# A change to a kernel

A Trainium2 kernel in raw Bass. Each change is traced through the code before it is run; then its result is given, and at the end why.

## The inputs

From the reference program:

~~~python
D_MODEL = 1024
BATCH = 1
SEQ = 256
DEPTH = 2
N_A_LAYERS = DEPTH // 2
N_B_LAYERS = DEPTH - N_A_LAYERS
D_SSM = D_MODEL
SSM_GROUP = 16
N_GROUPS = D_SSM // SSM_GROUP
STATE = 64
N_HEADS = 16
HEAD_DIM = 64
D_ATT = N_HEADS * HEAD_DIM
D_FF = 2816
CONV_W = 3
Q_BLOCK = 128
EPS = 1e-6
DT_MIN = 1e-3
DT_MAX = 1e-1
N_HEADS_A = 16
N_KV_A = 4
HEAD_DIM_A = 64
WINDOW = 128
N_HEADS_B = 8
KEY_DIM_B = 128
VAL_DIM_B = 128
CONV_K = 4
CHUNK = 64
NUM_BUCKETS = 32
MAX_DISTANCE = 128
DN_ALPHA = (2 * DEPTH) ** 0.25
DN_BETA = (8 * DEPTH) ** -0.25
LN_EPS = 1e-5
NORM_EPS = 1e-6
NEG_INF = -1e30
Q_A = N_HEADS_A * HEAD_DIM_A
KV_W = N_KV_A * HEAD_DIM_A
QK_B = N_HEADS_B * KEY_DIM_B
V_B = N_HEADS_B * VAL_DIM_B
CONV_CH = 2 * QK_B + V_B
SPLIT_SIZES = (Q_A, KV_W, KV_W, CONV_CH, N_HEADS_B, N_HEADS_B, V_B, 2 * D_MODEL)
N_IN = sum(SPLIT_SIZES)
SPLIT_POINTS = tuple(int(s) for s in np.cumsum(SPLIT_SIZES)[:-1])
_drawn_inputs = setup_inputs
def setup_inputs(seed=0):
    out = dict(first_inputs(seed))
    for name, value in second_inputs(seed + 1).items():
        if name != "x":
            out[name + "_2"] = value
    return out
def setup_inputs(seed=0):
    import zlib
    import numpy as np
    out = dict(_drawn_inputs(seed))
    spreads = {}
    factors = {'norm_mix': 5.139,
     'norm_ffn': 2.668,
     'norm_kv': 5.112,
     'norm_final': 2.723,
     'ssm_a_re': 8.0,
     'ssm_b_re': 3.231,
     'ssm_b_im': 3.204,
     'ssm_c_re': 3.255,
     'ssm_c_im': 3.207,
     'ffn_conv_b': 7.917,
     'dn_norm_g_2': 6.942,
     'sinks_2': 8.0,
     'rel_bias_2': 3.131}
    for name, (base, spread) in spreads.items():
        noise = np.random.default_rng([zlib.crc32(name.encode()), seed]).standard_normal(out[name].shape)
        drawn = base * np.exp(spread * noise) if base else spread * noise
        out[name] = __import__('jax').numpy.asarray(drawn.astype(out[name].dtype))
    for name, factor in factors.items():
        out[name] = (out[name] * factor).astype(out[name].dtype)
    return out
~~~

## The kernel

This version passes the check below. Parts that the changes do not touch are left out, as marked.

~~~python
import math
from contextlib import ExitStack
import numpy as np
import concourse.bass as bass
from concourse import mybir
F32 = mybir.dt.float32
F32R = mybir.dt.float32r
ALU = mybir.AluOpType
ACT = mybir.ActivationFunctionType
AX_X = mybir.AxisListType.X
P = 128
SEQ = 256
D = 1024
KT = D // P
TT = SEQ // P
D_FF = 2816
FT = D_FF // P
DEPTH = 2
EPS = 1e-6
LN_EPS = 1e-5
NORM_EPS = 1e-6
ALPHA = (2 * DEPTH) ** 0.25
# ... lines 23 to 39 left out
PK, PN = 4, 512
RAW, SPL = 2, 3
TRP = 4
MERGED = range(1, 10)
# ... lines 44 to 49 left out
CONV_COLS = CONV_T // 4
SIDE = CONV_COLS + 3
C_ID, C_LE, C_GE, C_GT, C_ONE = (i * P for i in range(5))
# ... lines 53 to 97 left out
def plan():
    panels, gemms = [], {}
    def add(name, w, index, ktiles, columns):
        cols = []
        for c0, c1 in columns:
            ps = []
# ... lines 104 to 107 left out
        gemms[name] = cols
# ... lines 109 to 112 left out
    def ffn(f, up, down, index):
        add(f"up{f}", up, index, KT, paired(D_FF))
        add(f"down{f}", down, index, FT, straight(D))
# ... lines 116 to 125 left out
    for i in range(DEPTH):
        ffn(2 + 2 * i, "ffn_w13_2", "ffn_w2_2", (i, 0))
        add(f"win{i}", "w_in_2", (i,), KT, straight(3072, 1536) + straight(1536) + straight(3072, 4624))
        for j in range(2):
            add(f"brA{i}_{j}", "w_branch_a_2", (i,), KT, straight(PN, j * PN))
        add(f"brB{i}", "w_branch_b_2", (i,), KT, straight(D))
# ... lines 132 to 138 stand in the diff
    [("ffn_conv_w", 66, 0)],
    [("ffn_conv_w", 66, 66)],
# ... lines 141 to 143 left out
def build(nc, T, out):
    panels, gemms = plan()
    n_panels = len(panels)
    es = ExitStack()
    with es:
        def sb(name, shape, dt=F32, stack=es):
            return stack.enter_context(nc.sbuf_tensor(name, shape, dt))
        sems = {}
        def sem(name):
            if name not in sems:
                sems[name] = es.enter_context(nc.semaphore(name))
            return sems[name]
        raw = sb("raw", [P, RAW, PK, PN])
        w_hi = sb("w_hi", [P, SPL, PK, PN], F32R)
        w_lo = sb("w_lo", [P, SPL, PK, PN], F32R)
# ... lines 159 to 164 left out
        xT = sb("xT", [P, KT, 2, SEQ], F32R)
        x = sb("x", [P, TT, D])
        xn = sb("xn", [P, TT, D])
# ... lines 168 to 172 left out
        mv = sb("mv", [P, TT, 2])
        nrm = sb("nrm", [P, 4, TT])
# ... lines 175 to 180 left out
        ident = const(C_ID)
        xT_hi, xT_lo = xT[:, :, 0, :], xT[:, :, 1, :]
        gb = sb("gb", [P, 2, D])
# ... lines 184 to 226 left out
        hT_hi = sb("hT_hi", [P, FT, SEQ], F32R, s2)
        hT_lo = sb("hT_lo", [P, FT, SEQ], F32R, s2)
        hbuf = sb("hbuf", [P, 2, 2, SEQ], F32, s2)
# ... lines 230 to 287 left out
        turn_banks = [es.enter_context(nc.psum_tensor(f"trp{i}", [P, 1024], F32)) for i in range(2)]
        trp = [turn_banks[i // 2][:, 512 * (i % 2):512 * (i % 2) + 512] for i in range(TRP)]
        ftab_d = nc.dram_tensor("ftab_d", (HEADS, P, P), F32, kind="Internal").ap()
        raw_loaded = [sem(f"raw_loaded{i}") for i in range(RAW)]
        hi_ready, lo_ready, panel_used = sem("hi_ready"), sem("lo_ready"), sem("panel_used")
        acc_ready = sem("acc_ready")
        acc_freed = [sem("acc_freed0"), sem("acc_freed1")]
        use, filled = {}, {}
        n_use = n_fill = 0
        def uses(name, count, gemm=None):
            nonlocal n_use, n_fill
            use[name] = n_use
            for j in range(count):
                if gemm:
                    filled[n_use] = (panel_used, gemms[gemm][j][-1] + 1)
                else:
                    n_fill += 1
                    filled[n_use] = (acc_ready, n_fill)
# ... lines 306 to 317 stand in the diff
                for _ in range(2 if j in MERGED else 1):
                    filled[n_use] = (panel_used, ps[-1] + 1)
                    n_use += 1
# ... lines 321 to 366 left out
        def side_panel(i, n):
            j, k = SIDE + n // 2, n % 2
            ps = gemms[f"win{i}"][j]
# ... lines 370 to 372 left out
        def wait_filled(eng, u):
            eng.wait_ge(*filled[u])
        def freed(u):
            return acc_freed[u % 2], 1
        tsplits = {}
# ... lines 378 to 381 left out
        for name in ["ffn0", "mix1", "kv", "ffn1", "final"]:
            tsplit_no(name)
        for i in range(DEPTH):
            for name in ["ln0", "delta", "mixed", "ln1"] + ["ln2"] * (i < DEPTH - 1):
# ... lines 386 to 391 stand in the diff
        shifted = {f"ln{j}_{i}": 3 * i + j for i in range(DEPTH) for j in range(3)}
        def gain_of(name):
            c0, c1 = cols[:, 0, :], cols[:, 1, :]
            if name.startswith("ln"):
                j, i = int(name[2]), int(name[4])
                at = (i * 3 + j) * 8
                return c0[:, 48 + at:48 + at + 8], c1[:, at:at + 8]
            at = {"mix0": 0, "mix1": 8, "ffn0": 16, "ffn1": 24, "kv": 32, "final": 96}[name]
            return c0[:, at:at + 8], None
# ... lines 401 to 411 left out
        def A4(u, f=4):
            return acc[u % 2][:, :].rearrange("p (n t) -> p n t", n=f)
# ... lines 414 to 416 left out
        def up_tiles(f, j):
            if j in MERGED:
                v = folds[:, j % 2]
            else:
                v = A4(place(f"up{f}", j))
# ... lines 422 to 427 stand in the diff
            return acc[u % 2][:, :].rearrange("p (h m) -> p h m", h=8)
# ... lines 429 to 439 left out
        class Steps:
# ... lines 441 to 445 left out
            def settle(self, but=0):
                self.eng.wait_ge(self.sem, self.n - but)
        def wait_evacuated(eng, u):
            eng.wait_ge(acc_freed[u % 2], u // 2 + 1)
        def rows_of(name):
            src = T[name]
# ... lines 452 to 455 left out
        def _(sp):
# ... lines 457 to 473 left out
            for p, (w, index, k0, kt, (c0, c1)) in enumerate(panels):
                if p >= n_panels:
                    break
                src = T[w]
                for i in index:
                    src = src[i]
                src = src[k0 * P:(k0 + kt) * P, :].rearrange("(k p) n -> p k n", p=P)
# ... lines 481 to 499 left out
                sp.wait_ge(sem("out_ready"), n + 1)
# ... lines 501 to 503 left out
        def _(pool):
            step = Steps(pool, "pool_steps")
            tt = nc.gpsimd.tensor_tensor
            ts = nc.gpsimd.tensor_scalar
            def do(ins):
                step(ins)
                step.settle()
# ... lines 511 to 519 left out
                    tt(nrm[:, 3, one], nrm[:, 0, one], nrm[:, 1, one], ALU.pow).then_inc(sem("root_ready"), 1)
# ... lines 521 to 527 left out
            for p in range(4):
                pool.wait_ge(panel_used, p + 1)
                pool.sem_inc(lo_ready, 1)
            pool.wait_ge(sem("ftab_stored"), 16)
            order = list(naturals)
            def load_gain(name):
                if name == "final":
                    pool.dma_start(gb[:, 0, :], T["norm_final"].partition_broadcast(P)).then_inc(sem("gain_in"), 32)
                else:
                    j, i = int(name[2]), int(name[4])
                    pool.dma_start(gb[:, 0, :], T["ln_g_2"][i, j].partition_broadcast(P)).then_inc(sem("gain_in"), 16)
# ... lines 539 to 545 stand in the diff
            for name in ("ffn0", "mix1", "ffn1", "final"):
                inverse_root(name)
            next_gain("final")
            for i in range(DEPTH):
                inverse_root(f"ln0_{i}")
                for c in range(PORTIONS):
                    hs, n = slice(c * PORTION, (c + 1) * PORTION), PORTIONS * i + c
                    pool.wait_ge(lo_ready, gemms[f"win{i}"][0][0] + SPL + 2 + c)
# ... lines 554 to 572 left out
        def _(act):
# ... lines 574 to 582 left out
            def split_hi(p):
                if p >= n_panels:
                    return
                act.wait_ge(raw_loaded[p % RAW], 32 * (p // RAW + 1))
                if p >= SPL:
                    act.wait_ge(panel_used, p - SPL + 1)
                kt = panels[p][3]
                A(w_hi[:, p % SPL, 0:kt, :], raw[:, p % RAW, 0:kt, :], ACT.Copy).then_inc(hi_ready, 1)
            def gemm(name, evacuate, after=None, columns=None, hold=False, inside=False):
                for j, ps in enumerate(gemms[name][:columns]):
                    for p in ps[:-1]:
                        split_hi(p + SPL)
                    evacuate(j, place(name, j))
                    if inside:
                        pass
                    elif not hold or j < len(gemms[name]) - 1:
# ... lines 599 to 604 stand in the diff
                    n = 4 * tsplits[name] + g
                    act.wait_ge(sem("turned"), n + 1)
                    tr = trp[n % TRP][:, :].rearrange("p (k t) -> p k t", k=2)
                    if gain is None:
                        A(to_hi[:, 2 * g:2 * g + 2, :], tr, ACT.Copy).then_inc(sem("xhi_ready"), 2)
                        continue
                    for k in range(2):
                        kk = 2 * g + k
                        if bias is None:
                            ins = A(to_hi[:, kk, :], tr[:, k], ACT.Copy, scale=gain[:, kk:kk + 1])
# ... lines 615 to 625 stand in the diff
                        for half, v in enumerate(bank_parts(f"up{f}", j)):
                            A(folds[:, j % 2, 2 * half:2 * half + 2], v[:, :, 1], ACT.Copy).then_inc(sem("fold_copied"), 1)
                        act.wait_ge(sem("gate_folded"), folded_no(f, j))
                    else:
                        wait_filled(act, u)
                    if f < 2:
                        for n in range(2):
                            c = 2 * j + n
                            ins = A(h[:, n], g[:, n], ACT.Identity, scale=cols[:, 2 + f, 2 * FT + c:2 * FT + c + 1],
                                    bias=cols[:, 1, 48 + f * FT + c:48 + f * FT + c + 1])
                            ins.then_inc(sem("tap_ready"), 1)
                        split_hi(gemms[f"up{f}"][j][-1] + SPL)
                        act.wait_ge(sem("conv_ready"), 2 * hn + 2)
                        A(h, h, ACT.Silu).then_inc(sem("gate_ready"), 1)
# ... lines 640 to 652 stand in the diff
            A(par[:, 2, :], acc[u % 2][:, 2 * PAIRS:3 * PAIRS], ACT.Exp).then_inc(*freed(u))
            step.settle()
            act.sem_inc(sem("par_ready"), 1)
            act.sem_inc(hi_ready, 4)
# ... lines 657 to 662 left out
            A(cols[:, 0, 0:n], acc[u % 2][:, 0:n], ACT.Copy).then_inc(*freed(u))
            wait_evacuated(act, u)
            gain, _ = gain_of("mix0")
# ... lines 666 to 692 left out
            def token_lags(half, ks):
                fs = slice(4 * half, 4 * half + 4)
                for k in ks:
                    for lag in range(Q):
                        to = u_lags[32 * lag:32 * lag + 32, 16 * half + k:16 * half + 16:4, :]
# ... lines 698 to 832 left out
            for j in range(2):
                u = use["oT"] + j
                wait_filled(act, u)
                A(xT_hi[:, 4 * j:4 * j + 4, :], A4(u), ACT.Copy).then_inc(sem("ohi_ready"), 1)
# ... lines 837 to 846 stand in the diff
                        for n in range(4):
                            c = 4 * j + n
                            A(qkT[:, c, :], A4(u)[:, n], ACT.Copy, scale=cols[:, 4 + i, 3 * CONV_T + c:3 * CONV_T + c + 1]).then_inc(sem("tap4_ready"), 1)
                    elif j < CONV_COLS + 2:
                        wait_filled(act, u)
                        c = 4 * (j - CONV_COLS)
                        A(qaT[:, c:c + 4, :], A4(u), ACT.Copy, scale=HD ** -0.5).then_inc(*freed(u))
                    else:
# ... lines 855 to 859 left out
                        A(va[:, :, :], acc[u % 2][:, 512:1024].rearrange("p (t n) -> p t n", t=TT), ACT.Copy).then_inc(*freed(u))
                def conv_silu(j, u):
                    if 1 <= j <= CONV_COLS:
                        wait_evacuated(act, u - 1)
                        c = slice(4 * j - 4, 4 * j)
                        A(qkT[:, c, :], qkT[:, c, :], ACT.Silu).then_inc(sem("qkv_ready"), 1)
# ... lines 866 to 868 left out
                def squares(n):
# ... lines 870 to 876 stand in the diff
                gemm(f"win{i}", win, conv_silu, columns=SIDE)
# ... lines 878 to 880 left out
                A(sm[:, 8], b[:, :, 0:8], ACT.Exp, scale=-1.0).then_inc(sem("beta_exp"), 1)
# ... lines 882 to 888 left out
                A(sm[:, 2], sm[:, 2], ACT.Ln, bias=1.0).then_inc(sem("dt_ln"), 1)
# ... lines 890 to 906 left out
                def gate_columns(j):
                    for t in range(TT):
                        if j < SIDE + 2:
                            to = sz[:, t, (j - SIDE) * PN:(j - SIDE + 1) * PN]
                        else:
                            g, c = divmod(j - SIDE - 2, 2)
                            to = gates[:, t, g, c * PN:(c + 1) * PN]
                        A(to, trp[2 + t][:, :], ACT.Copy).then_inc(sem("gate_columns"), 1)
                def beside(n):
                    j, last, p = side_panel(i, n)
# ... lines 917 to 993 left out
                split_hi(gemms[f"brA{i}_1"][0][0] + SPL)
                tsplit(f"delta_{i}")
                split_hi(gemms[f"brA{i}_1"][-1][-1] + SPL)
                gemm(f"brB{i}", lambda j, u: None, hold=True)
# ... lines 998 to 1008 stand in the diff
            V_ = nc.vector
            def do(ins):
                step(ins)
                step.settle()
            def split_lo(p):
                if p >= n_panels:
                    return
                dve.wait_ge(hi_ready, p + 1)
                kt = panels[p][3]
                V_.tensor_tensor(w_lo[:, p % SPL, 0:kt, :], raw[:, p % RAW, 0:kt, :], w_hi[:, p % SPL, 0:kt, :].bitcast(F32),
                                 ALU.subtract).then_inc(lo_ready, 1)
            late = []
            def gemm(name, evacuate, after=None, hold=0, columns=None, inside=False):
                last = gemms[name][:columns][-1][-1]
                for j, ps in enumerate(gemms[name][:columns]):
                    for p in ps[:-1]:
                        if p <= last - hold:
                            split_lo(p + SPL)
                    evacuate(j, place(name, j))
                    if not inside and ps[-1] <= last - hold:
                        split_lo(ps[-1] + SPL)
                    if after:
                        after(j, place(name, j))
                late.extend(range(last - hold + 1 + SPL, last + 1 + SPL))
# ... lines 1033 to 1039 left out
            def moments(t, eps, center):
                one = slice(t, t + 1)
                step.settle()
                do(V_.bn_aggr(mv[:, t, :], stat[:, t].rearrange("p c s -> p (c s)")))
                if center:
                    V_.tensor_scalar(nrm[:, 0, one], mv[:, t, 1:2], eps, None, ALU.add).then_inc(sem("var_ready"), 1)
# ... lines 1046 to 1082 stand in the diff
                    dve.wait_ge(sem("xhi_ready"), 2 * n + 2)
                    tr = trp[n % TRP][:, :].rearrange("p (k t) -> p k t", k=2)
                    ks = slice(2 * g, 2 * g + 2)
                    if gain is None:
# ... lines 1087 to 1104 stand in the diff
                        return V_.tensor_tensor(xs, xs, A2(u)[:, ts], ALU.add)
                    return V_.scalar_tensor_tensor(xs, xs, scale, A2(u)[:, ts], ALU.mult, ALU.add)
# ... lines 1107 to 1114 stand in the diff
                        return
                    dve.wait_ge(sem("first_tokens"), residuals[name] + 1)
# ... lines 1117 to 1144 stand in the diff
                        dve.wait_ge(sem("fold_copied"), 2 * n - 1)
                        V_.tensor_tensor(g, g, gs[:, :, 0], ALU.add).then_inc(sem("gate_folded"), 1)
                        dve.wait_ge(sem("fold_copied"), 2 * n)
                        ins = V_.tensor_tensor(up, up, us[:, :, 0], ALU.add)
                        if u is None:
                            ins.then_inc(sem("turn_freed"), 1)
                            dve.wait_ge(sem("turn_freed"), turns.index((f"up{f}", j)) + 1)
                        else:
                            ins.then_inc(*freed(u + 1))
                            dve.wait_ge(sem("gate_folded"), n)
                            dve.sem_inc(*freed(u))
                            wait_evacuated(dve, u + 1)
                    if f < 2:
                        for n in range(2):
                            c = 2 * j + n
                            dve.wait_ge(sem("tap_ready"), 2 * hn + 2)
# ... lines 1161 to 1164 left out
                    dve.wait_ge(sem("gate_ready"), hn + 1)
# ... lines 1166 to 1169 left out
                        ins.then_inc(*freed(u))
                def hidden(j, u):
# ... lines 1172 to 1182 stand in the diff
            V_.memset(Bm[ST:P, :, :, :, 0:GH].rearrange("p r k l h -> p (r k l) h"), 0.0).then_inc(sem("Bm_cleared"), 1)
            for t in range(TT):
# ... lines 1185 to 1188 left out
                if t == 0:
# ... lines 1190 to 1192 left out
                    dve.sem_inc(sem("mag_in"), 1)
# ... lines 1194 to 1236 left out
            def input_rows(g):
                ks = slice(8 * g, 8 * g + 8)
# ... lines 1239 to 1311 left out
            for g in range(4):
                ks = slice(8 * g, 8 * g + 8)
# ... lines 1314 to 1363 left out
                V_.scalar_tensor_tensor(spS[:, hs, :], zS[:, hs, :], 0.0, spS[:, hs, :], ALU.max, ALU.add).then_inc(sem("sp_ready"), 1)
            def remainders(i):
# ... lines 1366 to 1372 stand in the diff
            late_splits()
            for i in range(4, 8):
# ... lines 1375 to 1387 left out
            for j in range(2):
                u = use["oT"] + j
                dve.wait_ge(sem("ohi_ready"), j + 1)
                V_.tensor_tensor(xT_lo[:, 4 * j:4 * j + 4, :], A4(u), xT_hi[:, 4 * j:4 * j + 4, :].bitcast(F32), ALU.subtract).then_inc(*freed(u))
            late_splits()
            gemm("o", add_to_x("o", "ffn1", EPS), hold=2)
            turned("ffn1")
# ... lines 1395 to 1402 stand in the diff
                        t = use[f"bdT{i}"]
                        wait_filled(dve, t)
# ... lines 1405 to 1408 left out
                    for back in (1, 2, 3):
# ... lines 1410 to 1415 left out
                                step(ins)
                        if back < 3:
# ... lines 1418 to 1427 stand in the diff
                dve.wait_ge(sem("misc_in"), 64)
# ... lines 1429 to 1431 left out
                dve.sem_inc(sem("dt_raw"), 1)
# ... lines 1433 to 1643 left out
                def gate_b(j, u):
# ... lines 1645 to 1649 left out
                    V_.tensor_tensor(g, g, A2(u), ALU.mult).then_inc(*freed(u))
# ... lines 1651 to 1655 left out
                    ga = gates[:, :, 0, j * PN:(j + 1) * PN]
                    V_.tensor_tensor(ga, ga, g, ALU.add).then_inc(sem("mix_ready"), 1)
# ... lines 1658 to 1666 stand in the diff
        def _(pe):
            mm = nc.tensor.matmul
            def claim(u):
                if u >= 2:
                    pe.wait_ge(acc_freed[u % 2], u // 2)
                return acc[u % 2]
# ... lines 1673 to 1709 left out
            def values(name, j, u, src, p, i):
                out = acc[u % 2][:, 512:1024].rearrange("p (t n) -> p t n", t=TT)
                _, _, k0, kt, _ = panels[p]
                for t in range(TT):
                    for k in range(kt):
                        tok = slice(t * P, t * P + P)
# ... lines 1716 to 1719 left out
            def tokens(name, j, u, src, ready=None, arriving=None):
                out = A2(u)
                claim(u)
                for i, p in enumerate(gemms[name][j]):
# ... lines 1724 to 1746 left out
                    by_tokens = name in residuals and j == len(gemms[name]) - 1
# ... lines 1748 to 1752 left out
                    for k in range(kt):
                        for t in range(TT):
                            tok = slice(t * P, t * P + P)
# ... lines 1756 to 1759 left out
            def by_halves(ps, out, src):
                pe.wait_ge(lo_ready, ps[-1] + 1)
                for t in range(TT):
                    tok = slice(t * P, t * P + P)
# ... lines 1764 to 1774 left out
            class Arriving:
                def __init__(self, name, between=None):
                    self.at, self.between = 8 * tsplits[name], between
                def leading(self, k):
                    pe.wait_ge(sem("xhi_ready"), self.at + k + 1)
                def rest(self, k):
                    pe.wait_ge(sem("xlo_ready"), self.at + k + 1)
# ... lines 1782 to 1784 left out
            def turn(name, src, groups=range(4)):
                for g in groups:
                    n = 4 * tsplits[name] + g
                    if n >= TRP:
                        pe.wait_ge(sem("xlo_ready"), 2 * (n - TRP + 1))
# ... lines 1790 to 1793 left out
                    ins.then_inc(sem("turned"), 1)
            def turn_norm(name, between=None):
                if name != "mix0":
# ... lines 1797 to 1814 stand in the diff
                        pe.wait_ge(sem("turn_freed"), turns.index((name, j)))
                else:
                    claim(u)
                    claim(u + 1)
                out = bank_parts(name, j)
                def tiles(p, weights, tokens_of, places, first, last):
                    _, _, k0, kt, _ = panels[p]
                    for n in range(4):
                        for k in range(kt):
                            ins = mm(places(out[n // 2][:, n % 2]), weights[:, p % SPL, k, n * P:n * P + P], tokens_of(k0 + k), start=first and k == 0,
                                     stop=last and k == kt - 1, skip_group_check=True)
                    return ins
                def leading(p, first, last):
                    pe.wait_ge(hi_ready, p + 1)
                    return tiles(p, w_hi, lambda k: xT[:, k], lambda tile: tile, first, last)
                def rest(p):
                    pe.wait_ge(lo_ready, p + 1)
# ... lines 1832 to 1844 stand in the diff
                    tokens(f"down{f}", j, use[f"down{f}"] + j, hT,
                           lambda k0, kt: pe.wait_ge(sem("hlo_ready"), f * 11 + (k0 + kt) // 2))
# ... lines 1847 to 1854 left out
            ins.then_inc(acc_ready, 1)
# ... lines 1856 to 1990 left out
                def products(tokens_of, w, first=False, last=False):
                    for k in ks:
                        for t in range(TT):
                            ins = mm(A2(u)[:, t], tokens_of[:, k, t * P:t * P + P], w[:, p % SPL, k % PK, :], start=first and k == 0,
                                     stop=last and k == KT - 1, skip_group_check=True)
                    return ins
# ... lines 1997 to 2062 left out
            for j in range(2):
                u = use["oT"] + j
                a = claim(u)
                for i in range(4 * j, 4 * j + 4):
                    pe.wait_ge(sem("w_ready"), i + 1)
                    for h in range(2):
# ... lines 2069 to 2072 left out
                        ins = mm(o[:, P:SEQ], vn_[:, 1, d], zS[:, head, SEQ:SW], start=False, stop=True, skip_group_check=True)
                ins.then_inc(acc_ready, 1)
            for j in range(2):
# ... lines 2076 to 2082 stand in the diff
                def sum_squares(n):
                    g = (2, 3, 0, 1)[n]
# ... lines 2085 to 2340 left out
                    pe.wait_ge(sem("mix_ready"), 2 * i + h + 1)
                    turn(f"mixed_{i}", gates[:, :, 0, :], range(2 * h, 2 * h + 2))
# ... lines 2343 to 2352 stand in the diff
def kernel(**inputs):
    import concourse.bacc as _bacc
# ... lines 2355 to 2364 left out
~~~

## The check

Each version is built for the chip and then run in the instruction-level simulator with its race detector on. The run must end, and the outputs must be finite and agree with the reference within bounds. A version can fail by a data race, a semaphore race, a deadlock, NaN or inf, wrong values, a read of memory that it has not written, or a refusal by the build. The simulator fills memory that was never written with NaN and refuses most reads of bytes that still belong to an earlier tile.

## Change 1, to the kernel above

~~~diff
--- before.py
+++ after.py
@@ -132,7 +132,7 @@
         add(f"wo{i}", "w_out_2", (i,), KT, straight(D))
         ffn(3 + 2 * i, "ffn_w13_2", "ffn_w2_2", (i, 1))
     return panels, gemms
-XN = 3
+XN = 4
 COLUMN_TILES = [
     [("norm_mix", 16), ("norm_ffn", 16), ("norm_kv", 8), ("ssm_d", 8), ("ln_g_2", 48), ("norm_final", 8)],
     [("ln_b_2", 48), ("ffn_conv_b", 44)],
@@ -306,12 +306,17 @@
                 n_use += 1
         def gemm_uses(name):
             uses(name, len(gemms[name]), name)
-        pairs_at, turns = {}, []
+        pairs_at, turns, turned_at = {}, [], {}
+        def by_tokens(name):
+            return int(name[2:]) >= 2
         def up_uses(name):
             nonlocal n_use
             use[name] = n_use
             for j, ps in enumerate(gemms[name]):
                 pairs_at[name, j] = None if j in MERGED and j % 2 else n_use
+                if j == 1 and by_tokens(name):
+                    turned_at[name] = n_use
+                    uses(f"turned_{name}", 1)
                 if pairs_at[name, j] is None:
                     turns.append((name, j))
                     continue
@@ -386,6 +391,7 @@
                 tsplit_no(f"{name}_{i}")
         norms = {n: i for i, n in enumerate(
             ["mix0", "ffn0", "mix1", "ffn1", "final"] + [f"ln{j}_{i}" for i in range(DEPTH) for j in range(3)])}
+        staggered = ["final", "ln1_0", "ln2_0", "ln1_1"]
         naturals = {n: i for i, n in enumerate(["final"] + [f"ln{j}_{i}" for i in range(DEPTH) for j in range(3)])}
         residuals = {n: i for i, n in enumerate(
             ["glu", "down0", "o", "down1"] + [n for i in range(DEPTH) for n in (f"down{2 + 2 * i}", f"wo{i}", f"down{3 + 2 * i}")])}
@@ -422,6 +428,8 @@
             return v[:, 0:2], v[:, 2:4]
         def folded_no(f, j):
             return f * len(MERGED) + j - MERGED.start + 1
+        def turned_tokens(b, t):
+            return turn_banks[b][:, :].rearrange("p (k t n) -> p k t n", k=4, t=TT)[:, :, t, :]
         def A2(u):
             return acc[u % 2][:, :].rearrange("p (t n) -> p t n", t=2)
         def A8(u):
@@ -539,7 +547,7 @@
                     pool.dma_start(gb[:, 1, :], T["ln_b_2"][i, j].partition_broadcast(P)).then_inc(sem("gain_in"), 16)
             def next_gain(name):
                 n = naturals[name]
-                pool.wait_ge(sem("xnat_ready"), n + 1)
+                pool.wait_ge(sem("xn_ready"), XN * (norms[name] + 1))
                 load_gain(order[n + 1])
             pool.wait_ge(sem("E_ready"), 4)
             load_gain("final")
@@ -599,6 +607,10 @@
                         split_hi(ps[-1] + SPL)
                     if after:
                         after(j, place(name, j))
+            def leading(name, t):
+                for b in range(2):
+                    act.wait_ge(sem("turned"), 4 * tsplits[name] + 2 * t + b + 1)
+                    A(xT_hi[:, 4 * b:4 * b + 4, t * P:t * P + P], turned_tokens(b, t), ACT.Copy).then_inc(sem("xhi_ready"), 2)
             def tsplit(name, gain=None, bias=None, groups=range(4), to=xT):
                 to_hi = to[:, :, 0, :]
                 for g in groups:
@@ -615,11 +627,15 @@
                         else:
                             ins = A(to_hi[:, kk, :], tr[:, k], ACT.Identity, scale=gain[:, kk:kk + 1], bias=bias[:, kk:kk + 1])
                         ins.then_inc(sem("xhi_ready"), 1)
-            def ffn(f):
+            def ffn(f, name=None):
                 def gate(j, u):
                     hn = f * 11 + j
                     if hn >= 2:
                         act.wait_ge(sem("hlo_ready"), hn - 1)
+                    if j == 0 and name:
+                        wait_filled(act, u)
+                        A(hbuf[:, hn % 2], A2(u)[:, :, 0:PN // 2], ACT.Silu).then_inc(sem("gate_ready"), 1)
+                        return
                     h, (g, _) = hbuf[:, hn % 2], up_tiles(f, j)
                     if j in MERGED:
                         act.wait_ge(panel_used, gemms[f"up{f}"][j][-1] + 1)
@@ -640,13 +656,22 @@
                     else:
                         A(h, g, ACT.Silu).then_inc(sem("gate_ready"), 1)
                 def hidden(j, u):
+                    if j == 0 and name:
+                        v = turned_at[f"up{f}"]
+                        wait_filled(act, v)
+                        A(hT_hi[:, 0:2, :], A4(v)[:, 0:2], ACT.Copy).then_inc(sem("hhi_ready"), 1)
+                        return
                     if j in MERGED:
                         act.wait_ge(sem("fold_gated"), folded_no(f, j))
                     else:
                         wait_evacuated(act, u)
                     A(hT_hi[:, 2 * j:2 * j + 2, :], hbuf[:, (f * 11 + j) % 2], ACT.Copy).then_inc(sem("hhi_ready"), 1)
+                if name:
+                    leading(name, 0)
+                    split_hi(gemms[f"up{f}"][0][-1] + 1)
+                    leading(name, 1)
                 gemm(f"up{f}", gate, hidden, inside=f < 2)
-                gemm(f"down{f}", lambda j, u: None)
+                gemm(f"down{f}", lambda j, u: None, hold=f >= 1 and f % 2 == 1 and f < 5)
             u = use["par"]
             wait_filled(act, u)
             step(A(par[:, 0:2, :], acc[u % 2][:, 0:2 * PAIRS].rearrange("p (q k) -> p q k", q=2), ACT.Copy))
@@ -837,10 +862,9 @@
             gemm("o", lambda j, u: None)
             tsplit("ffn1", *gain_of("ffn1"))
             ffn(1)
-            tsplit("final", *gain_of("final"))
             for i in range(DEPTH):
-                ffn(2 + 2 * i)
-                tsplit(f"ln0_{i}", *gain_of(f"ln0_{i}"))
+                ffn(2 + 2 * i, "final" if i == 0 else f"ln2_{i - 1}")
+                tsplit(f"ln0_{i}")
                 def win(j, u):
                     if j < CONV_COLS:
                         wait_filled(act, u)
@@ -870,7 +894,7 @@
                     g = (2, 3, 0, 1)[n]
                     act.wait_ge(sem("qkv_ready"), CONV_COLS * (i + 1))
                     if n < 2:
-                        act.wait_ge(sem("xnat_ready"), naturals[f"ln0_{i}"] + 1)
+                        act.wait_ge(sem("xn_ready"), XN * (norms[f"ln0_{i}"] + 1))
                     else:
                         act.wait_ge(sem("ss_summed"), 4 * i + n - 1)
                     A(xn[:, n % 2, :], qkT[:, 4 * g:4 * g + 4, :].rearrange("p c t -> p (c t)"), ACT.Square).then_inc(sem("squares"), 1)
@@ -998,11 +1022,8 @@
                 tsplit(f"mixed_{i}", groups=range(2))
                 split_hi(gemms[f"brB{i}"][-1][-1] + SPL)
                 tsplit(f"mixed_{i}", groups=range(2, 4))
-                gemm(f"wo{i}", lambda j, u: None)
-                tsplit(f"ln1_{i}", *gain_of(f"ln1_{i}"))
-                ffn(3 + 2 * i)
-                if i < DEPTH - 1:
-                    tsplit(f"ln2_{i}", *gain_of(f"ln2_{i}"))
+                gemm(f"wo{i}", lambda j, u: None, hold=True)
+                ffn(3 + 2 * i, f"ln1_{i}")
         @block.vector
         def _(dve):
             step = Steps(dve, "dve_steps")
@@ -1046,37 +1067,32 @@
                 else:
                     do(V_.tensor_tensor(nrm[:, 2, one], mv[:, t, 0:1], mv[:, t, 0:1], ALU.mult))
                     V_.scalar_tensor_tensor(nrm[:, 0, one], nrm[:, 2, one], eps, mv[:, t, 1:2], ALU.add, ALU.add).then_inc(sem("var_ready"), 1)
-            def norm(name, center=False, ts=range(TT)):
+            def norm(name, ts=range(TT)):
                 for t in ts:
                     dve.wait_ge(sem("root_ready"), TT * norms[name] + t + 1)
                     for c in (slice(0, D),) if t == 0 else (slice(0, PN), slice(PN, D)):
-                        if center:
-                            ins = V_.tensor_scalar(xn[:, t, c], x[:, t, c], mv[:, t, 0:1], nrm[:, 3, t:t + 1], ALU.subtract, ALU.mult)
-                        else:
-                            ins = V_.tensor_scalar(xn[:, t, c], x[:, t, c], nrm[:, 3, t:t + 1], None, ALU.mult)
-                        ins.then_inc(sem("xn_ready"), 1)
-            def natural(name, part):
-                step_no, t = divmod(part, TT)
-                if part == 0:
-                    dve.wait_ge(sem("gain_in"), 32 * (naturals[name] + 1))
-                if step_no == 0:
-                    ins = V_.tensor_tensor(x[:, t, :], xn[:, t, :], gb[:, 0, :], ALU.mult)
-                else:
-                    ins = V_.tensor_tensor(x[:, t, :], x[:, t, :], gb[:, 1, :], ALU.add)
-                if part == (1 if name == "final" else 3):
-                    ins.then_inc(sem("xnat_ready"), 1)
-                else:
-                    do(ins)
-            def norm_out(name, t):
+                        ins = V_.tensor_scalar(xn[:, t, c], x[:, t, c], nrm[:, 3, t:t + 1], None, ALU.mult)
+                        ins.then_inc(sem("xn_ready"), 1 if t else 2)
+            def norm_natural(name, t, ready):
                 dve.wait_ge(sem("gain_in"), 32 * (naturals[name] + 1))
                 halves = (slice(0, PN), slice(PN, D))
+                if name == "final":
+                    dve.wait_ge(sem("root_ready"), TT * norms[name] + t + 1)
+                    for c in halves:
+                        V_.scalar_tensor_tensor(x[:, t, c], x[:, t, c], nrm[:, 3, t:t + 1], gb[:, 0, c], ALU.mult, ALU.mult).then_inc(sem(ready), 1)
+                    return
                 for c in halves:
                     step(V_.scalar_tensor_tensor(xn[:, t, c], x[:, t, c], mv[:, t, 0:1], gb[:, 0, c], ALU.subtract, ALU.mult))
                 dve.wait_ge(sem("root_ready"), TT * norms[name] + t + 1)
                 for n, c in enumerate(halves):
                     step.settle(1 - n)
-                    V_.scalar_tensor_tensor(x[:, t, c], xn[:, t, c], nrm[:, 3, t:t + 1], gb[:, 1, c], ALU.mult, ALU.add).then_inc(sem("out_ready"), 1)
-            def tsplit(name, gain=None, bias=None, groups=range(4), to=xT):
+                    V_.scalar_tensor_tensor(x[:, t, c], xn[:, t, c], nrm[:, 3, t:t + 1], gb[:, 1, c], ALU.mult, ALU.add).then_inc(sem(ready), 1)
+            def rest(name, t, b):
+                n = 8 * tsplits[name] + 4 * t + 2 * b + 2
+                dve.wait_ge(sem("xhi_ready"), n)
+                ks, tok = slice(4 * b, 4 * b + 4), slice(t * P, t * P + P)
+                V_.tensor_tensor(xT_lo[:, ks, tok], turned_tokens(b, t), xT_hi[:, ks, tok].bitcast(F32), ALU.subtract).then_inc(sem("xlo_ready"), 2)
+            def tsplit(name, gain=None, groups=range(4), to=xT):
                 to_hi, to_lo = to[:, :, 0, :], to[:, :, 1, :]
                 for g in groups:
                     n = 4 * tsplits[name] + g
@@ -1087,18 +1103,11 @@
                         V_.tensor_tensor(to_lo[:, ks, :], tr, to_hi[:, ks, :].bitcast(F32), ALU.subtract).then_inc(sem("xlo_ready"), 2)
                         continue
                     leading = to_hi[:, ks, :].bitcast(F32)
-                    if bias is not None:
-                        for k in range(2):
-                            kk = 2 * g + k
-                            step(V_.tensor_scalar(hbuf[:, n % 2, k], leading[:, k], bias[:, kk:kk + 1], None, ALU.subtract))
-                        leading = hbuf[:, n % 2]
                     for k in range(2):
                         kk = 2 * g + k
-                        if bias is not None:
-                            step.settle(1 - k)
                         V_.scalar_tensor_tensor(to_lo[:, kk, :], tr[:, k], gain[:, kk:kk + 1], leading[:, k],
                                                 ALU.mult, ALU.subtract).then_inc(sem("xlo_ready"), 1)
-            def add_to_x(name, to, eps, center=False, scale=None, nat=None):
+            def add_to_x(name, to, eps, center=False, scale=None):
                 def add(u, j, ts):
                     xs = x[:, ts, j * PN:j * PN + PN]
                     if scale is None:
@@ -1107,8 +1116,6 @@
                 def evacuate(j, u):
                     if j < len(gemms[name]) - 1:
                         wait_filled(dve, u)
-                        if nat is not None:
-                            dve.wait_ge(sem("xnat_ready"), naturals[nat] + 1)
                         add(u, j, slice(0, TT)).then_inc(*freed(u))
                         wait_evacuated(dve, u)
                         statistics(j)
@@ -1117,28 +1124,42 @@
                     do(add(u, j, slice(0, 1)))
                     statistics(j, 0, 1)
                     moments(0, eps, center)
-                    if to:
-                        norm(to, center, range(1))
-                    else:
-                        norm_out(f"ln2_{DEPTH - 1}", 0)
+                    normed(0)
                     wait_filled(dve, u)
                     add(u, j, slice(1, TT)).then_inc(*freed(u))
                     wait_evacuated(dve, u)
                     statistics(j, 1)
                     moments(1, eps, center)
-                    if to:
-                        norm(to, center, range(1, TT))
+                    if to in staggered:
+                        rest(to, 0, 0)
+                    normed(1)
+                def normed(t):
+                    if to is None:
+                        norm_natural(f"ln2_{DEPTH - 1}", t, "out_ready")
+                    elif to in naturals:
+                        norm_natural(to, t, "xn_ready")
                     else:
-                        norm_out(f"ln2_{DEPTH - 1}", 1)
+                        norm(to, range(t, t + 1))
                 return evacuate
             def turned(name, to=xT):
-                tsplit(name, *gain_of(name), groups=range(2), to=to)
-                split_lo(late.pop(0))
-                tsplit(name, *gain_of(name), groups=range(2, 4), to=to)
+                if name in staggered:
+                    rest(name, 0, 1)
+                    rest(name, 1, 0)
+                    split_lo(late.pop(0))
+                    rest(name, 1, 1)
+                else:
+                    gain = None if name in naturals else gain_of(name)[0]
+                    tsplit(name, gain, groups=range(2), to=to)
+                    split_lo(late.pop(0))
+                    tsplit(name, gain, groups=range(2, 4), to=to)
                 late_splits()
-            def ffn(f, to, eps, center=False, scale=None, nat=None):
+            def ffn(f, to, eps, center=False, scale=None):
                 def gate(j, u):
                     hn = f * 11 + j
+                    if j == 0 and f >= 2:
+                        dve.wait_ge(sem("gate_ready"), hn + 1)
+                        V_.tensor_tensor(hbuf[:, hn % 2], hbuf[:, hn % 2], A2(u)[:, :, PN // 2:PN], ALU.mult).then_inc(*freed(u))
+                        return
                     h, (g, up) = hbuf[:, hn % 2], up_tiles(f, j)
                     if j in MERGED:
                         n, (gs, us) = folded_no(f, j), bank_parts(f"up{f}", j)
@@ -1172,11 +1193,15 @@
                     hn = f * 11 + j
                     dve.wait_ge(sem("hhi_ready"), hn + 1)
                     ts_ = slice(2 * j, 2 * j + 2)
+                    if j == 0 and f >= 2:
+                        v = turned_at[f"up{f}"]
+                        V_.tensor_tensor(hT_lo[:, ts_, :], A4(v)[:, 0:2], hT_hi[:, ts_, :].bitcast(F32), ALU.subtract).then_inc(*freed(v))
+                        wait_evacuated(dve, v)
+                        dve.sem_inc(sem("hlo_ready"), 1)
+                        return
                     V_.tensor_tensor(hT_lo[:, ts_, :], hbuf[:, hn % 2], hT_hi[:, ts_, :].bitcast(F32), ALU.subtract).then_inc(sem("hlo_ready"), 1)
-                    if nat is not None and j in (2, 4, 6, 8)[:2 if nat == "final" else 4]:
-                        natural(nat, j // 2 - 1)
                 gemm(f"up{f}", gate, hidden, inside=f < 2)
-                gemm(f"down{f}", add_to_x(f"down{f}", to, eps, center, scale, nat), hold=2)
+                gemm(f"down{f}", add_to_x(f"down{f}", to, eps, center, scale), hold=2)
             tt, ts, stt = V_.tensor_tensor, V_.tensor_scalar, V_.scalar_tensor_tensor
             def pr(i):
                 return par[:, i, :]
@@ -1366,7 +1391,7 @@
                 dve.wait_ge(*spot_filled(f"rem{i}"))
                 hs = slice(2 * i, 2 * i + 2)
                 V_.tensor_tensor(zS[:, hs, :], zS[:, hs, :], spot_heads(f"rem{i}"), ALU.subtract).then_inc(spot_freed(f"rem{i}")[0], 1)
-            gemm("q", lambda j, u: None if j else tsplit("kv", *gain_of("kv")))
+            gemm("q", lambda j, u: None if j else tsplit("kv", gain_of("kv")[0]))
             gemm("k", lambda j, u: None, hold=1)
             for i in range(4):
                 scores(i)
@@ -1395,8 +1420,7 @@
             ffn(1, "final", EPS)
             turned("final")
             for i in range(DEPTH):
-                last = "final" if i == 0 else f"ln2_{i - 1}"
-                ffn(2 + 2 * i, f"ln0_{i}", 4 * LN_EPS, True, 2 * ALPHA, last)
+                ffn(2 + 2 * i, f"ln0_{i}", 4 * LN_EPS, True, 2 * ALPHA)
                 turned(f"ln0_{i}")
                 def short_conv(j, u):
                     if j == SIDE - 1:
@@ -1418,10 +1442,7 @@
                             step.settle()
                     step.settle()
                     ins.then_inc(*freed(u))
-                def natural_part(j, u):
-                    if 1 <= j <= 4:
-                        natural(f"ln0_{i}", j - 1)
-                gemm(f"win{i}", short_conv, natural_part, columns=SIDE)
+                gemm(f"win{i}", short_conv, columns=SIDE)
                 u = use[f"bd{i}"]
                 b = acc[u % 2][:, 0:2 * TT * 8].rearrange("p (t n) -> p t n", t=TT)
                 dve.wait_ge(sem("beta_exp"), i + 1)
@@ -1658,9 +1679,9 @@
                 gemm(f"brB{i}", gate_b, hold=1)
                 tsplit(f"mixed_{i}", groups=range(2, 4))
                 late_splits()
-                gemm(f"wo{i}", add_to_x(f"wo{i}", f"ln1_{i}", LN_EPS, True, ALPHA, f"ln0_{i}"), hold=2)
+                gemm(f"wo{i}", add_to_x(f"wo{i}", f"ln1_{i}", LN_EPS, True, ALPHA), hold=2)
                 turned(f"ln1_{i}")
-                ffn(3 + 2 * i, f"ln2_{i}" if i < DEPTH - 1 else None, 4 * LN_EPS, True, 2 * ALPHA, f"ln1_{i}")
+                ffn(3 + 2 * i, f"ln2_{i}" if i < DEPTH - 1 else None, 4 * LN_EPS, True, 2 * ALPHA)
                 if i < DEPTH - 1:
                     turned(f"ln2_{i}")
         @block.tensor
@@ -1797,18 +1818,64 @@
                     if tsplits[name]:
                         pe.wait_ge(sem("xlo_ready"), 8 * tsplits[name])
                     stay_warm(trp[3], 2)
+                src = x if name in naturals else xn
                 for t in range(TT):
-                    pe.wait_ge(sem("xn_ready"), XN * norms[name] + t + 1)
                     for g in range(4):
-                        if t and g == 2:
-                            pe.wait_ge(sem("xn_ready"), XN * norms[name] + XN)
+                        if g % 2 == 0:
+                            pe.wait_ge(sem("xn_ready"), XN * norms[name] + 2 * t + g // 2 + 1)
                         for k in range(2):
-                            ins = nc.tensor.transpose(trp[g][:, (2 * k + t) * P:(2 * k + t + 1) * P], xn[:, t, (2 * g + k) * P:(2 * g + k + 1) * P], ident)
+                            ins = nc.tensor.transpose(trp[g][:, (2 * k + t) * P:(2 * k + t + 1) * P], src[:, t, (2 * g + k) * P:(2 * g + k + 1) * P], ident)
                         if t:
                             ins.then_inc(sem("first_turned" if name == "mix0" else "turned"), 1)
                     if between and t == 0:
                         between()
-            def merged(name, j):
+            def turn_tokens(name, t):
+                for b in range(2):
+                    pe.wait_ge(sem("xn_ready"), XN * norms[name] + 2 * t + b + 1)
+                    for k in range(4):
+                        ins = nc.tensor.transpose(turn_banks[b][:, (2 * k + t) * P:(2 * k + t + 1) * P], x[:, t, (4 * b + k) * P:(4 * b + k + 1) * P], ident)
+                    ins.then_inc(sem("turned"), 1)
+            def staggered_tokens(name, gemm):
+                u, ps = use[gemm], gemms[gemm][0]
+                out = A2(u)
+                claim(u)
+                def products(t, b, src, w, first=False, last=False):
+                    for k in range(PK):
+                        ins = mm(out[:, t], src[:, 4 * b + k, t * P:t * P + P], w[:, ps[b] % SPL, k, :], start=first and k == 0,
+                                 stop=last and k == PK - 1, skip_group_check=True)
+                    return ins
+                def leading(t, b):
+                    pe.wait_ge(sem("xhi_ready"), 8 * tsplits[name] + 4 * t + 2 * b + 2)
+                def rest(t, b):
+                    pe.wait_ge(sem("xlo_ready"), 8 * tsplits[name] + 4 * t + 2 * b + 2)
+                pe.wait_ge(sem("xlo_ready"), 8 * tsplits[name])
+                turn_tokens(name, 0)
+                pe.wait_ge(hi_ready, ps[0] + 1)
+                leading(0, 0)
+                products(0, 0, xT_hi, w_hi, first=True)
+                pe.wait_ge(lo_ready, ps[0] + 1)
+                products(0, 0, xT_hi, w_lo)
+                pe.wait_ge(hi_ready, ps[1] + 1)
+                leading(0, 1)
+                products(0, 1, xT_hi, w_hi)
+                rest(0, 0)
+                products(0, 0, xT_lo, w_hi)
+                turn_tokens(name, 1)
+                leading(1, 0)
+                products(1, 0, xT_hi, w_hi, first=True)
+                products(1, 0, xT_hi, w_lo)
+                rest(0, 1)
+                products(0, 1, xT_lo, w_hi)
+                leading(1, 1)
+                products(1, 1, xT_hi, w_hi)
+                rest(1, 0)
+                products(1, 0, xT_lo, w_hi).then_inc(panel_used, 1)
+                pe.wait_ge(lo_ready, ps[1] + 1)
+                products(0, 1, xT_hi, w_lo, last=True)
+                products(1, 1, xT_hi, w_lo)
+                rest(1, 1)
+                products(1, 1, xT_lo, w_hi, last=True).then_inc(panel_used, 1)
+            def merged(name, j, between=None):
                 u = place(name, j)
                 if u is None:
                     if turns.index((name, j)):
@@ -1832,13 +1899,25 @@
                     return tiles(p, w_lo, lambda k: xT_hi[:, k, :], lambda tile: tile[:, 0], False, False)
                 p, q = gemms[name][j]
                 leading(p, True, False)
+                if between:
+                    between()
                 rest(p).then_inc(panel_used, 1)
                 rest(q)
                 leading(q, False, True).then_inc(panel_used, 1)
+            def turned_group(name):
+                hn, v = int(name[2:]) * 11, turned_at[name]
+                wait_evacuated(pe, use[name])
+                a = claim(v)
+                for k in range(2):
+                    for t in range(TT):
+                        ins = nc.tensor.transpose(a[:, (2 * k + t) * P:(2 * k + t + 1) * P], hbuf[:, hn % 2, t, k * P:k * P + P], ident)
+                ins.then_inc(acc_ready, 1)
             def ffn(f, xname):
                 for j in range(11):
-                    if j in MERGED:
-                        merged(f"up{f}", j)
+                    if j == 0 and xname in staggered:
+                        staggered_tokens(xname, f"up{f}")
+                    elif j in MERGED:
+                        merged(f"up{f}", j, (lambda: turned_group(f"up{f}")) if j == 1 and xname in staggered else None)
                     else:
                         features(f"up{f}", j, place(f"up{f}", j), xs, arriving=Arriving(xname))
                 for j in range(2):
@@ -2076,7 +2155,6 @@
                 tokens("o", j, use["o"] + j, xs, lambda k0, kt: wait_evacuated(pe, use["oT"] + k0 // 4))
             turn_norm("ffn1")
             ffn(1, "ffn1")
-            turn_norm("final")
             for i in range(DEPTH):
                 ffn(2 + 2 * i, "final" if i == 0 else f"ln2_{i - 1}")
                 turn_norm(f"ln0_{i}")
@@ -2343,10 +2421,7 @@
                 mixed_half(0)
                 for j in range(2):
                     tokens(f"wo{i}", j, use[f"wo{i}"] + j, xs, arriving=Arriving(f"mixed_{i}", lambda: mixed_half(1)))
-                turn_norm(f"ln1_{i}")
                 ffn(3 + 2 * i, f"ln1_{i}")
-                if i < DEPTH - 1:
-                    turn_norm(f"ln2_{i}")
 INPUTS = """x norm_mix norm_ffn norm_kv norm_final ssm_w_in ssm_a_re ssm_a_im ssm_log_dt ssm_b_re ssm_b_im ssm_c_re
 ssm_c_im ssm_d ssm_w_glu kv_w attn_w_q attn_w_o ffn_w_up ffn_conv_w ffn_conv_b ffn_w_down rel_bias_2 ln_g_2 ln_b_2
 ffn_w13_2 ffn_w2_2 w_in_2 conv_w_2 a_log_2 dt_bias_2 dn_norm_g_2 sinks_2 w_branch_a_2 w_branch_b_2 w_out_2""".split()
~~~

### Trace

1. The hunks, in the diff's order.
 - `XN` goes from 3 to 4.
 - `turned_at` adds one accumulator use per up GEMM with f ≥ 2. `staggered` and `turned_tokens` are new.
 - `next_gain` and the squares wait on `xn_ready` in place of `xnat_ready`.
 - ACT gains `leading`, a token-major gate for j = 0, a hidden copy from the turned group, and holds on `down1`, `down3` and `wo`.
 - DVE's `norm_natural` writes x directly. `rest` splits `turn_banks` by token tile. The `natural` parts and the bias path go.
 - PE gains `turn_tokens`, `staggered_tokens` and `turned_group`, and `turn_norm` reads x for natural names.

2. `xn_ready` counts. `norm` gives 2 for t = 0 and 1+1 for t = 1, total 4. `norm_natural` gives 2 per t, total 4. "final" has norms index 4, so its total ends at 20, and `next_gain("final")` waits for `XN * 5` = 20. The last name, `ln2_1`, increments `out_ready` and is followed by no `xn_ready` user. The counts agree.

3. Is gb overwritten early? The last gb read of a name carries its last `xn_ready` increment, and Pool waits for it. Each name adds 32 to `gain_in`. DVE now waits for `gain_in` inside the first token's norm. That needs Pool to load ln1's gain before it blocks on ln1's second variance. Those Pool lines (554 to 572) are left out, so no fault is charged.

4. In `norm_natural`, the two `step` writes of xn are followed by `settle(1)` and then `settle(0)`, which cover halves 0 and 1. mv was settled by `do(V_.bn_aggr...)`. The Trainium skill warns that VectorE's drain does not make same-engine read-after-write safe; these waits do. ACT overwrites xn with squares only after all four increments of ln0. This closes.

5. Accumulator uses. Take u0 for j = 0. At j = 1 `pairs_at` is None and v = u0+1 is inserted, so j = 2 takes v+1 and v+2. DVE frees u0 in the multiply and v in the subtraction. PE's `turned_group` waits for u0's evacuation and claims v, whose earlier holder is u0-1. `acc_ready` is incremented in the same order as `n_fill`. For f = 2, hn = 22, the hbuf slot is 0, and ACT's `hlo_ready` wait of 21 covers its last reader. `hlo_ready` reaches 23 only after ACT and DVE have consumed v, hence after PE's transposes read hbuf.

6. Layout. `A2(u)[:, :, 0:256]` holds the gate for two token tiles and 256:512 holds up. The turned group writes (2k+t)*128, so `A4(v)[:, 0:2]` is feature tile by 256 tokens. The shape matches `hT_hi[:, 0:2]`.

7. Panel splits. Let s be the first up panel. ACT's hold skips `split_hi(s+2)`, and `split_hi(gemms[f"up{f}"][0][-1] + 1)` is exactly s+2. It waits for `panel_used` s, which the finished previous GEMM supplies. DVE's hold of 2 leaves s+1 and s+2 late. PE asks for the low part of s first, already split, and for that of s+1 after `rest(1, 0)`, where `late.pop(0)` supplies it. The odd-f test holds down1 and down3, both before a staggered ffn; down5 is free. No cycle appears.

8. `staggered_tokens` arithmetic. All four (t, b) pairs receive hi·hi, hi·lo and lo·hi. start is set once per bank, `out[:, 0]` and `out[:, 1]`. The first `panel_used` follows the last use of panel s and the second that of s+1. With N = tsplits[name], `turned` goes 4N+1 to 4N+4, and `xhi_ready` and `xlo_ready` step by 2 to 8N+8. Values hold.

9. PSUM banks of the turned data. `turn_banks[b]` is 1024 fp32, two banks. `turn_tokens` writes columns (2k+t)*128: for k = 0, t = 0 is 0:128 and t = 1 is 128:256. Both token tiles therefore lie in every bank of `turn_banks[b]`. Can PE write t = 1 while t = 0 is still read?
 - b = 0: PE passes `rest(0, 0)` before `turn_tokens(name, 1)`, so DVE has read t = 0 there, and `leading(0, 1)` covers ACT. This half closes.
 - b = 1: ACT is covered by `leading(0, 1)`. DVE reads this half in `rest(name, 0, 1)`, the first line of `turned`, after `normed(1)`. PE's matching `rest(0, 1)` comes after `turn_tokens(name, 1)`, not before.

10. Could the `xn_ready` wait order it? For t = 1, b = 1 PE waits for XN*norms + 4, given by the last instruction of `normed(1)`. DVE issues `rest(name, 0, 1)` after that instruction. The increment releases PE: PE transposes into columns 128:256, 384:512 and so on of `turn_banks[1]`, while DVE reads columns 0:128, 256:384 and so on of the same banks and partitions. DVE's own wait, 8N+4 on `xhi_ready`, was met by ACT's t = 0 copies. No other semaphore stands between them. DVE reads 512 elements from PSUM, several hundred ns, so overlap is the ordinary schedule.

11. Does disjointness of columns excuse it? The Trainium skill, PSUM page, states that a TensorE write and a VectorE read in one bank and quadrant collide even at disjoint columns and raise `PSUM_COLLISION`, with wrong data read. Before the change, `turn_norm` wrote both token tiles of trp[g] before `turned` released any reader, and the next turn waited for `xlo_ready`. The new split removes that property.

12. A second pair in the same bank: ACT's `leading(name, 1)` with b = 1 starts at `turned` 4N+4 and reads `turn_banks[1]`, while DVE may still be in `rest(name, 0, 1)`. The same page counts read against read as a collision. `rest(1, 0)` and `rest(1, 1)` each wait for ACT's copy of their own half, so they close.

13. In the staggered turns xT is rewritten only after `turned`, which follows the earlier matmuls on PE, and those complete in order. The merged j = 1 group reuses the turn banks after `rest(1, 1)` reached 8N+8. x tile 0 is transposed while DVE writes tile 1, which is disjoint SBUF.

14. Weighing: counts, panel order and arithmetic hold. The standing fault is the unordered PE write and DVE read in the banks of `turn_banks[1]`, first met at "final" and likely on every run. By addresses alone nothing overlaps, so a pass remains possible only if same-bank access is not flagged. The forecast is a PSUM bank conflict.

Verdict before the run: it fails with a data race (chance of passing: 36 in 100).

### Result

The version failed with a data race.

~~~text
PsumBankConflict: PSUM bank conflict (core 0): PE WRITE(trp1) and the earlier DVE READ(trp1) both use PSUM bank 6, partitions 0-31, and nothing orders them: the earlier instruction is DVE instruction #603 and engine PE is only synchronized with DVE instructions through #602.
Prior Instruction I-4623 : DVE TensorTensor out=[dt.float32r@xT_set+2304:[[4096, 128], [512, 4], [1, 128]]] in=[dt.float32@trp1_set:[[1024, 128], [256, 4], [1, 128]], dt.float32@xT_set+2048:[[4096, 128], [512, 4], [1, 128]]] op=AluOpType.subtract  update:S[xlo_ready]+=2
Current Instruction I-10800 :  PE Matmult wait:S[xn_ready]>=20 out=[dt.float32@trp1_set+128:[[1024, 128], [1, 128]]] in=[dt.float32@cst_set:[[1817, 128], [1, 128]], dt.float32@x_set+1536:[[2048, 128], [1, 128]]] start_tensor_calc=True stop_tensor_calc=True is_transpose=True tile_size=(128, 128) tile_position=(0, 0) 
~~~

## Trying a fix

Steps 9 and 10 found this fault: I-4623 is `rest(name, 0, 1)` for "final", DVE #603. I-10800 opens `turn_tokens(name, 1)` with b = 1, and its `xn_ready` 20 reaches only #602. PE must also wait for 8N+4 on `xlo_ready`; this also orders step 12's ACT read.

~~~diff
--- before.py
+++ after.py
@@ -1833,4 +1833,6 @@
                 for b in range(2):
                     pe.wait_ge(sem("xn_ready"), XN * norms[name] + 2 * t + b + 1)
+                    if t:
+                        pe.wait_ge(sem("xlo_ready"), 8 * tsplits[name] + 2 * b + 2)
                     for k in range(4):
                         ins = nc.tensor.transpose(turn_banks[b][:, (2 * k + t) * P:(2 * k + t + 1) * P], x[:, t, (4 * b + k) * P:(4 * b + k + 1) * P], ident)
~~~

The new wait puts every DVE read of token tile 0 before PE's writes of tile 1 in the same turn banks. It closes no cycle: `rest(name, 0, 1)` needs only ACT's copies of tile 0, which need nothing from PE's second turn, and `normed(1)` precedes it. The count 8N+4 comes from DVE alone. What remains is a second fault hidden behind the first, such as Pool's unprinted gain loads or the shifted accumulator uses. Chance of passing: 73 in 100.

The patched version passed the check.

The pass confirms that `8 * tsplits[name] + 2 * b + 2` orders the reported pair without a deadlock; the patched version was not run on a chip. It cures the fault. At b = 0 the wait only repeats `rest(0, 0)`. At b = 1 PE gives up overlapping its last transposes with DVE's subtraction. Issuing `rest(to, 0, 1)` beside `rest(to, 0, 0)`, before `normed(1)`, is another, untried place.

## Why change 1 failed

The rule is bank by bank, from the Trainium skill's PSUM page and the check alike: a TensorE write and a VectorE read of the same bank and quadrant must be ordered one after the other, disjoint columns or not. Before the change, both token tiles of a bank were written before any reader of that bank was released, and the next turn waited for `xlo_ready`.

A chip would be harmed too wherever the two overlap in time (not run): colliding reads mostly get wrong data.

The trace in hindsight. The forecast before the first run was right. Steps 9 and 10 decided it, and they hold. Step 3 rested on left-out Pool lines; the patched version's pass settles that doubt for the simulator. Step 14's doubt whether same-bank access is flagged is settled: it is. Step 12's second pair was never reported. The patched version orders it as well, because PE's last increment of `turned` for the name now follows DVE's read, and ACT waits for that increment.

To carry over. When a change splits a PSUM turn into stages so that one stage is written while another is still read, check per bank and quadrant, not per column, that the writer waits for every other engine's read of the earlier stage, and that two engines' reads there are ordered too; a semaphore raised by an instruction issued before that read does not cover it.
